# A change to a kernel

A Trainium2 kernel in raw Bass. Each change is traced through the code before it is run; then its result is given, and at the end why.

## The inputs

From the reference program:

~~~python
D_MODEL = 2048
BATCH = 1
SEQ = 256
DEPTH = 1
HEAD_DIM = 128
N_HEAD_SLOTS = 8
DILATED_GROUPS = ((128, 1), (512, 4), (2048, 16))
N_GROUPS = len(DILATED_GROUPS)
ATTN_WIDTH = N_HEAD_SLOTS * HEAD_DIM
POOL_WINDOWS = (2, 4, 8, 16)
N_POOL_GROUPS = len(POOL_WINDOWS)
POOL_WIDTH = D_MODEL // 2
POOL_GROUP = POOL_WIDTH // N_POOL_GROUPS
N_BRANCHES = 2
SPLIT_SIZES = (N_GROUPS * ATTN_WIDTH,
               N_GROUPS * ATTN_WIDTH,
               N_GROUPS * ATTN_WIDTH,
               ATTN_WIDTH,
               POOL_WIDTH,
               POOL_WIDTH,
               N_BRANCHES * D_MODEL)
IN_WIDTH = sum(SPLIT_SIZES)
DEEPNORM_ALPHA = (2.0 * DEPTH) ** 0.25
DEEPNORM_BETA = (8.0 * DEPTH) ** -0.25
LN_EPS = 1e-5
NEG_INF = -1e30
kernel_name = "hybrid_dilated_attn_pool_gated_deepnorm"
_drawn_inputs = setup_inputs
def setup_inputs(seed: int = 0) -> dict:
    key = jax.random.key(seed)
    ks = jax.random.split(key, 11)
    f32 = jnp.float32
    x = jax.random.normal(ks[0], (BATCH, SEQ, D_MODEL), f32)
    w_in = jax.random.normal(ks[1], (DEPTH, D_MODEL, IN_WIDTH), f32) * D_MODEL ** -0.5
    b_gate = jax.random.normal(ks[2], (DEPTH, N_BRANCHES * D_MODEL), f32) * 0.02
    w_pool = jax.random.normal(ks[3], (DEPTH, N_POOL_GROUPS, POOL_GROUP, POOL_GROUP), f32) * POOL_GROUP ** -0.5
    pool_scale = 1.0 + 0.02 * jax.random.normal(ks[4], (DEPTH, POOL_WIDTH), f32)
    w_proj_attn = jax.random.normal(ks[5], (DEPTH, ATTN_WIDTH, D_MODEL), f32) * ATTN_WIDTH ** -0.5 * DEEPNORM_BETA
    w_proj_pool = jax.random.normal(ks[6], (DEPTH, POOL_WIDTH, D_MODEL), f32) * POOL_WIDTH ** -0.5 * DEEPNORM_BETA
    w_out = jax.random.normal(ks[7], (DEPTH, D_MODEL, D_MODEL), f32) * D_MODEL ** -0.5 * DEEPNORM_BETA
    ln_gamma = 1.0 + 0.02 * jax.random.normal(ks[8], (DEPTH, D_MODEL), f32)
    ln_beta = 0.02 * jax.random.normal(ks[9], (DEPTH, D_MODEL), f32)
    return {"x": x, "w_in": w_in, "b_gate": b_gate, "w_pool": w_pool, "pool_scale": pool_scale,
            "w_proj_attn": w_proj_attn, "w_proj_pool": w_proj_pool, "w_out": w_out,
            "ln_gamma": ln_gamma, "ln_beta": ln_beta}
def setup_inputs(seed=0):
    import zlib
    import numpy as np
    out = dict(_drawn_inputs(seed))
    spreads = {}
    factors = {'b_gate': 8.0,
     'pool_scale': 8.0,
     'w_proj_attn': 3.109,
     'ln_gamma': 2.862,
     'ln_beta': 2.783}
    for name, (base, spread) in spreads.items():
        noise = np.random.default_rng([zlib.crc32(name.encode()), seed]).standard_normal(out[name].shape)
        drawn = base * np.exp(spread * noise) if base else spread * noise
        out[name] = __import__('jax').numpy.asarray(drawn.astype(out[name].dtype))
    for name, factor in factors.items():
        out[name] = (out[name] * factor).astype(out[name].dtype)
    return out
~~~

## The kernel

This version passes the check below. Parts that the changes do not touch are left out, as marked.

~~~python
from contextlib import ExitStack
import numpy as np
import concourse.bass as bass
from concourse import mybir
F32 = mybir.dt.float32
F32R = mybir.dt.float32r
ALU = mybir.AluOpType
ACT = mybir.ActivationFunctionType
P = 128
SEQ = 256
D_MODEL = 2048
HEADS = 8
HEAD_DIM = 128
DILATED = ((128, 1), (512, 4), (2048, 16))
GROUPS = len(DILATED)
POOL_WINDOWS = (2, 4, 8, 16)
POOL_GROUP = 256
POOL_WIDTH = D_MODEL // 2
POOL_TILES = POOL_WIDTH // P
# ... lines 20 to 25 left out
TT = SEQ // P
KT = D_MODEL // P
OT = D_MODEL // P
HALF = KT // 2
CHUNK = KT * P
RING = 3
AHEAD = 2
# ... lines 33 to 35 left out
ABREAST = RING
SIDE_BY_SIDE = 6
BY_CHUNK = 3
# ... lines 39 to 46 stand in the diff
    return -(-GROUPS * (h + 1) // V_GROUP)
def has_values(h):
    return groups_by(h) > groups_by(h - 1)
# ... lines 50 to 59 left out
START = [sum(a_chunks(h) for h in range(before)) for before in range(A_STEPS + 1)]
POOL_MAP = START[A_STEPS]
BANKED = [A_BANKED * h + (j if j < QK else max(j - (a_chunks(h) - A_BANKED), QK))
          for h in range(A_STEPS) for j in range(a_chunks(h))]
def value_runs(group):
    first = group * V_GROUP % V_TILES
    fits = min(V_GROUP, V_TILES - first)
    runs = [(0, first, fits)] + ([(fits, 0, V_GROUP - fits)] if fits < V_GROUP else [])
    return [tuple(P * tile for tile in run) for run in runs]
B_FIRST = POOL_MAP + 1
# ... lines 70 to 76 stand in the diff
FROM = 1
SCORES_AFTER, SOFTMAX_SUM = QK, QK + 1
VALUE_PARTS = [TT * sum(len(value_runs(g)) for g in range(before)) for before in range(groups_by(A_STEPS - 1) + 1)]
# ... lines 80 to 84 left out
assert all(dilation % TT == 0 for _, dilation in DILATED[1:])
TOKENS = np.arange(SEQ).reshape(P, TT).T.reshape(-1)
def banked(n, j):
# ... lines 88 to 95 stand in the diff
        def sem(name):
            return ctx.enter_context(nc.semaphore(name))
        def psum(name, shape):
            return ctx.enter_context(nc.psum_tensor(name, shape, F32))
# ... lines 100 to 103 left out
        def place(at, items):
            made = []
            for name, shape, dt in items:
                made.append(nc.alloc_sbuf_tensor_at(name, [P] + shape, dt, offset=at))
                at += 4 * int(np.prod(shape))
            return at, made
# ... lines 110 to 122 left out
        at, (ya,) = place(at_ya, [("ya", [HEADS, 2, SEQ], F32R)])
        at_p = at
        at, (p_hi, p_lo) = place(at_p, [("p_hi", [POOL_TILES, SEQ], F32R),
                                        ("p_lo", [POOL_TILES, SEQ], F32R)])
        at_szp = at + skew
        at, (szp, corr, gate_f, th_gate, gate, mixed_f, sum_f) = place(at_szp, [
            ("szp", [POOL_TILES, SEQ], F32), ("corr", [2, SEQ], F32), ("gate_f", [2, SEQ], F32),
            ("th_gate", [2, SEQ], F32), ("gate", [2, SEQ], F32), ("mixed_f", [SEQ], F32),
            ("sum_f", [SEQ], F32)])
        at_phase = at
# ... lines 133 to 142 left out
        _, (first_raw,) = place(at_ya + 2048, [("first_raw", [KT * PIECE_COLS], F32)])
        assert at_ya + 2048 + KT * PIECE_COLS * 4 <= at_phase
        _, (zeros,) = place(at_ya, [("zeros", [512], F32R)])
        end_b, (yp, merged) = place(at_phase + (base - at_phase) % LINE, [
# ... lines 147 to 152 stand in the diff
        _, (shift_rows, row_parts) = place(at_szp, [
            ("shift_rows", [TT, P], F32R), ("row_parts", [D_MODEL], F32R)])
# ... lines 155 to 172 stand in the diff
            return (value_ps, mixed_ps)[t] if c % 2 == 0 else attn_ps[:, (2 + t) * 512:(3 + t) * 512]
        HALF_BLOCK = BLOCK // 2
        def last_sum(h):
# ... lines 176 to 180 left out
        tail_landed = sem("tail_landed")
        piece_hi_done = sem("piece_hi_done")
        piece_lo_done = sem("piece_lo_done")
        raw_landed = [sem(f"raw_landed{s}") for s in range(RING)]
# ... lines 185 to 187 left out
        hi_split = sem("hi_split")
        lo_split = sem("lo_split")
        chunk_done = sem("chunk_done")
        act_evac = sem("act_evac")
# ... lines 192 to 197 stand in the diff
        rows_merged = sem("rows_merged")
        merged_turned = sem("merged_turned")
# ... lines 200 to 212 left out
        mixed_free = sem("mixed_free")
        y_split = sem("y_split")
        pool_split = sem("pool_split")
        pool_ready = sem("pool_ready")
        yp_f_ready = sem("yp_f_ready")
        yp_hi_done = sem("yp_hi_done")
        yp_split = sem("yp_split")
        merged_split = sem("merged_split")
# ... lines 221 to 235 left out
        block = ctx.enter_context(nc.Block())
# ... lines 237 to 254 left out
            return k + 1 if q == 0 else PIECES[0][1] + q
        def parts_done(n, q):
# ... lines 257 to 262 stand in the diff
        def _(sp):
            def load(slot, chunk):
                sp.dma_start(w_raw[:, slot, :], stream_d[chunk, :, :]).then_inc(raw_landed[slot], 16)
            for q, (before, upto) in enumerate(PIECES):
                lies = slice(P * before * PIECE_COLS, P * upto * PIECE_COLS)
                sp.dma_start(piece_raw(q), first_d[lies].rearrange("(p c) -> p c", p=P)).then_inc(piece_landed[q], 16)
            for slot in range(RING):
                load(slot, RING + slot)
# ... lines 271 to 277 stand in the diff
                    sp.dma_start(w_raw[:, j, :],
# ... lines 279 to 285 stand in the diff
                t, cols = n // BLOCKS, slice(n % BLOCKS * BLOCK, (n % BLOCKS + 1) * BLOCK)
                sp.dma_start(out_d[t, :, cols], res[:, t, cols]).then_inc(out_landed, 16)
            sp.wait_ge(out_landed, 16 * TT * BLOCKS)
        @block.tensor
        def _(pe):
            mm, turn = nc.tensor.matmul, nc.tensor.transpose
            def product(out, a_hi, a_lo, b_hi, b_lo, first=True, last=True):
                mm(out, a_hi, b_hi, start=first, stop=False)
                mm(out, a_hi, b_lo, start=False, stop=False)
                return mm(out, a_lo, b_hi, start=False, stop=last)
            def k_tiles(slot, ks, moving, lo_count=None):
                for k in ks:
                    bank, tile, first, last = moving(k)
# ... lines 299 to 445 left out
            for i in range(A_STEPS - 1):
                head(i, i == 0)
# ... lines 448 to 498 stand in the diff
                    pe.wait_ge(rows_added, TT * (c - 2) + t + 1)
                return product(block_sum(c, t)[:, :], merged[:, k, 0, tokens], merged[:, k, 1, tokens],
                               out_weights(n, 0)[:, cols], out_weights(n, 1)[:, cols], k == 0, k == KT - 1)
            pe.wait_ge(merged_split, 2 * (BLOCKS - 1))
            for n in range(C_FIRST, CHUNKS - BLOCK_CHUNKS):
                if n == C_FIRST + BLOCK_CHUNKS - 1:
# ... lines 505 to 511 stand in the diff
                if n == C_FIRST:
                    turn_merged(BLOCKS - 1)
# ... lines 514 to 520 stand in the diff
                pe.wait_ge(rows_added, (TT + 2, TT * 3)[h])
                for k in range(KT):
                    n, kk = CHUNKS - BLOCK_CHUNKS + k // BLOCK_KT, k % BLOCK_KT
                    cols = slice(kk * BLOCK + h * HALF_BLOCK, kk * BLOCK + (h + 1) * HALF_BLOCK)
                    done = product(last_sum(h), merged[:, k, 0, P:SEQ], merged[:, k, 1, P:SEQ],
                                   out_weights(n, 0)[:, cols], out_weights(n, 1)[:, cols], k == 0, k == KT - 1)
                done.then_inc(last_rows_done, 1)
# ... lines 528 to 530 left out
            turn(value_ps[0:ROWS, 0:P], shift_parts[:, 1, 0:ROWS], ident[:, :]).then_inc(row_turned, 1)
# ... lines 532 to 537 left out
        def _(act):
# ... lines 539 to 542 left out
            def split_hi(n, j, i, per):
                landed(act, n, j, i, per)
                if n or j >= RING or per:
                    act.wait_ge(chunk_done, FROM + n + j - AHEAD + i * per)
                for half in range(2):
                    hi_part((n + j) % RING, half)
# ... lines 549 to 578 left out
            def head(i, first):
                for j in range(a_chunks(i)):
# ... lines 581 to 591 left out
                    if j in (z_attn_at(i), z_pool_at(i)):
                        act.wait_ge(proj_free, FROM + banked(n, 0) + 1)
                        z = int(j == z_pool_at(i))
                        activation(th_gate[:, z, :], gate_f[:, z, :], ACT.Tanh, scale=0.5).then_inc(tanh_done, 1)
            def mix_correction(i):
                act.wait_ge(mixed_ready, i + 1)
                activation(mixed_corr[:, :], mixed_ps[:, SEQ:2 * SEQ], ACT.Copy).then_inc(mixed_corr_done, 1)
            for i in range(A_STEPS - 1):
                head(i, i == 0)
                mix_correction(i)
# ... lines 602 to 653 stand in the diff
                activation(last_hi[:, cols], w_raw[:, (CHUNKS - 1) % RING, cols], ACT.Copy).then_inc(hi_split, 1)
            activation(rstd[:, 4:5], ident[:, 0:1], ACT.Sqrt)
# ... lines 656 to 659 left out
            activation(shift_rows[0:ROWS, 1, :], value_ps[0:ROWS, 0:P], ACT.Copy).then_inc(shift_rows_ready, 1)
        @block.vector
        def _(dve):
            tt, ts = nc.vector.tensor_tensor, nc.vector.tensor_scalar
            stt, copy = nc.vector.scalar_tensor_tensor, nc.vector.tensor_copy
            class Chain:
                count, per, i = 0, 0, 0
                def ready(self):
                    dve.wait_ge(vec, self.count + (self.i * self.per if self.per else 0))
                def add(self, ins):
                    ins.then_inc(vec, 1)
                    self.count += 1
                def link(self, ins):
                    self.add(ins)
                    self.ready()
# ... lines 675 to 681 left out
            def split_lo(n, j, i, per):
                slot = (n + j) % RING
                for half in range(2):
                    dve.wait_ge(hi_split, 2 * (n + j) + half + 1 + i * (2 * per))
                    lo_part(slot, half)
# ... lines 687 to 810 left out
            def gated_mix(i):
                dve.wait_ge(mixed_corr_done, i + 1)
                tt(mixed_f[:, :], mixed_ps[:, 0:SEQ], mixed_corr[:, :], ALU.add).then_inc(mixed_free, 1)
                dve.wait_ge(mixed_free, FROM + i + 1)
# ... lines 815 to 817 left out
                head(i, i == 0)
                gated_mix(i)
# ... lines 820 to 860 stand in the diff
                    tiles = slice(4 * b + 2 * m, 4 * b + 2 * m + 2)
# ... lines 862 to 881 stand in the diff
                    op0=ALU.mult, op1=ALU.add).then_inc(rows_added, 1)
            def statistics(c, t):
                dve.wait_ge(rows_added, TT * c + t + 1)
                chain.add(nc.vector.bn_stats(stats[:, t, c, :], res[:, t, c * BLOCK:(c + 1) * BLOCK]))
            def times_gamma(c, t):
                at = res[:, t, c * BLOCK:(c + 1) * BLOCK]
                chain.add(tt(at, at, gamma[:, c * BLOCK:(c + 1) * BLOCK], ALU.mult))
            def last_half(h):
                cols = slice((BLOCKS - 1) * BLOCK + h * HALF_BLOCK, (BLOCKS - 1) * BLOCK + (h + 1) * HALF_BLOCK)
                at = res[:, 1, cols]
                dve.wait_ge(last_rows_done, h + 1)
                stt(out=at, in0=at, scalar=ALPHA, in1=last_sum(h), op0=ALU.mult, op1=ALU.add).then_inc(rows_added, 1)
                dve.wait_ge(rows_added, TT * (BLOCKS - 1) + 1 + h + 1)
# ... lines 895 to 913 left out
            def normalise_here(t, c):
# ... lines 915 to 918 left out
                stt(out=at, in0=at, scalar=rstd[:, 2 + t:3 + t], in1=shifted[:, c % 2, :],
                    op0=ALU.mult, op1=ALU.add).then_inc(out_ready, 1)
            def normalise_rows(t, c):
                dve.wait_ge(norm_shift_ready, c)
                at = res[:, t, c * BLOCK:(c + 1) * BLOCK]
                stt(out=at, in0=at, scalar=rstd[:, 2 + t:3 + t], in1=norm_shift(c)[:, :],
                    op0=ALU.mult, op1=ALU.add).then_inc(out_ready, 1)
            def split_rows():
                chain.link(copy(rows_hi[0:ROWS, :].bitcast(F32R), rows[0:ROWS, :]))
                chain.link(ts(rows_signed[0:ROWS, :], rows_hi[0:ROWS, :], row_kind[0:ROWS, 1:2], None, ALU.mult))
                stt(out=row_parts[0:ROWS, :], in0=rows[0:ROWS, :], scalar=row_kind[0:ROWS, 0:1],
                    in1=rows_signed[0:ROWS, :], op0=ALU.mult, op1=ALU.add).then_inc(rows_split, 1)
            chain.link(nc.vector.memset(shift_parts[:, :, :], 1.0))
            for e in range(OT - 1):
                if e == 0:
# ... lines 934 to 951 stand in the diff
                    for t in range(TT):
                        statistics(c, t)
# ... lines 954 to 982 left out
        parts = []
# ... lines 984 to 987 left out
        rows.append(np.concatenate(parts, axis=1))
    return np.ascontiguousarray(np.stack(rows, axis=1))
# ... lines 990 to 1002 left out
def _stream(w_in, w_pool, w_proj_attn, w_proj_pool, w_out):
    cols = _tiles(w_in)
    qkv = GROUPS * HEADS
    z_attn, u_pool, z_pool = 3 * qkv, 3 * qkv + HEADS, 3 * qkv + HEADS + POOL_TILES
    gates = z_pool + POOL_TILES
    stream = np.empty((CHUNKS, P, CHUNK), np.float32)
# ... lines 1009 to 1021 left out
        n += a_chunks(h)
    stream[n] = w_pool.reshape(4, 2, P, POOL_GROUP).transpose(2, 0, 1, 3).reshape(P, CHUNK)
# ... lines 1024 to 1036 stand in the diff
    return np.concatenate([np.concatenate([part[:, before:upto].reshape(P, -1) for part in parts], axis=1).reshape(-1)
                           for before, upto in PIECES])
def kernel(x, w_in, b_gate, w_pool, pool_scale, w_proj_attn, w_proj_pool, w_out, ln_gamma, ln_beta):
# ... lines 1040 to 1042 left out
    w_in, b_gate, w_pool, pool_scale, w_proj_attn, w_proj_pool, w_out, ln_gamma, ln_beta = (
        np.asarray(a)[0] for a in (w_in, b_gate, w_pool, pool_scale, w_proj_attn, w_proj_pool, w_out,
                                   ln_gamma, ln_beta))
    coef, inv = _pool_tables()
    stream = _stream(w_in, w_pool, w_proj_attn, w_proj_pool, w_out)
    arrays = {
# ... lines 1049 to 1056 stand in the diff
        "row_kind": np.array([(0, 1), (1, -1), (0, 1), (0, 1), (1, -1)], np.float32),
        "identity": np.eye(P, dtype=np.float32),
        "mask": _mask(),
# ... lines 1060 to 1073 left out
~~~

## The check

Each version is built for the chip and then run in the instruction-level simulator with its race detector on. The run must end, and the outputs must be finite and agree with the reference within bounds. A version can fail by a data race, a semaphore race, a deadlock, NaN or inf, wrong values, a read of memory that it has not written, or a refusal by the build. The simulator fills memory that was never written with NaN and refuses most reads of bytes that still belong to an earlier tile. The race detector takes semaphore waits and drains, with what follows from them, as order. Queue order serves between TensorE's matmuls and transposes, except in the row-tile case below; on another engine it does not order a compute instruction's write after an earlier compute instruction's read, whatever the distance. It also counts as data races, when nothing orders them, two engines on one PSUM bank and 32-partition quadrant, reads included; two matmuls from different row tiles of one tiling mode into one bank and quadrant; and two Pool instructions in which different Q7 cores both read or both write the same 16 partitions, the cores being counted from each operand's start partition. A wait on an engine's compute instruction covers its earlier compute instructions. Most reads of SBUF or PSUM bytes last written under another tensor's name are refused, padding included.

## Change 1, to the kernel above

~~~diff
--- before.py
+++ after.py
@@ -39,8 +39,10 @@
 APART = (ABREAST - 1, ABREAST)
 PIECE_COLS = SEQ + ABREAST * P
 A_STEPS = HEADS
-GATE_CHUNKS, PROJ_CHUNKS = 4, 2
-SUMS = 2 * (GATE_CHUNKS + PROJ_CHUNKS)
+PATTERNS = ('CCCCCSCC', 'CCSCSCSC', 'CCSCSCSC', 'CCSCSCSC')
+GATES = len(PATTERNS)
+PAIRS = KT // 2
+PROJ_CHUNKS = 2
 QK, V_GROUP, V_CHUNKS, V_TILES = 2 * GROUPS, 4, 4, 6
 A_BANKED = QK + 3
 def groups_by(h):
@@ -70,7 +72,7 @@
 BLOCK = 512
 ROWS = 5
 BLOCKS = D_MODEL // BLOCK
-C_FIRST = B_FIRST + BLOCKS * SUMS
+C_FIRST = B_FIRST + GATES * PAIRS + 2 * BLOCKS * PROJ_CHUNKS
 CHUNKS = C_FIRST + OT
 BLOCK_CHUNKS = OT // BLOCKS
 BLOCK_KT = KT // BLOCK_CHUNKS
@@ -88,8 +90,29 @@
     return BANKED[n + j]
 def bank_of(n, j):
     return BANKED[n + j] % 2
-def sum_at(b, kind):
-    return B_FIRST + b * SUMS + (0, GATE_CHUNKS, 2 * GATE_CHUNKS, 2 * GATE_CHUNKS + PROJ_CHUNKS)[kind]
+COMBINED = max(row.count("S") for row in PATTERNS)
+def pairs_of(g):
+    row, seven = PATTERNS[g], PAIRS - COMBINED
+    kept = [pair for pair in range(PAIRS) if pair not in range(seven, seven + row.count("S"))]
+    made = list(range(seven, seven + row.count("S")))
+    return [(letter == "S", made.pop(0) if letter == "S" else kept.pop(0)) for letter in row]
+def gate_chunk(g):
+    return B_FIRST + g // 2 * (2 * PAIRS + 4 * PROJ_CHUNKS) + g % 2 * PAIRS
+def proj_chunk(b, side):
+    return gate_chunk(b // 2 * 2 + 1) + PAIRS + (b % 2 * 2 + side) * PROJ_CHUNKS
+WHOLE, RAW, SUMS = range(3)
+def b_items():
+    kinds = {n: (WHOLE,) for n in range(CHUNKS)}
+    for g in range(GATES):
+        kinds.update({gate_chunk(g) + p: (RAW, SUMS) for p, (seven, _) in enumerate(pairs_of(g)) if seven})
+    return [(kind, n) for n in range(CHUNKS) for kind in kinds[n]]
+ITEMS = b_items()
+ITEM = [next(i for i, (_, of) in enumerate(ITEMS) if of == n) for n in range(CHUNKS)] + [len(ITEMS)]
+C_ITEM = ITEM[C_FIRST]
+def sevens(i):
+    return sum(kind == SUMS for kind, _ in ITEMS[:i])
+def sevens_end(g):
+    return max(ITEM[gate_chunk(g) + p] for p, (seven, _) in enumerate(pairs_of(g)) if seven) + 2
 def layer_kernel(nc, first_d, x_d, stream_d, bias_d, scale_d, gamma_d, rows_d, row_kind_d, ident_d, mask_d,
                  coef_d, inv_d, beta_d, out_d):
     with ExitStack() as ctx:
@@ -147,6 +170,11 @@
             ("yp", [POOL_TILES, 2, SEQ], F32R), ("merged", [OT, 2, SEQ], F32R)])
         _, (yp_f,) = place(end_b - 2 * 2 * SEQ * 4, [("yp_f", [2, 2 * SEQ], F32)])
         _, (res,) = place(at_p, [("res", [TT, D_MODEL], F32)])
+        _, (gate_rows,) = place(at_p, [("gate_rows", [2, 2, TT, BLOCK], F32)])
+        at_merged = end_b - OT * 2 * SEQ * 4
+        _, (x_f, s_f) = place(at_merged, [("x_f", [COMBINED * 2, SEQ], F32), ("s_f", [4, COMBINED, P], F32)])
+        _, (x_sums,) = place(at_merged + OT * SEQ * 4, [("x_sums", [4, COMBINED, 2, P], F32R)])
+        assert 4 * COMBINED * 2 * P * 4 <= OT * SEQ * 4 - 2 * 2 * SEQ * 4
         _, (gamma, rows) = place(at_ya, [("gamma", [D_MODEL], F32), ("rows", [D_MODEL], F32)])
         _, (rows_hi, rows_signed) = place(at_phase, [
             ("rows_hi", [D_MODEL], F32), ("rows_signed", [D_MODEL], F32)])
@@ -155,18 +183,27 @@
         _, (last_hi, last_lo, beta, shifted) = place(base, [
             ("last_hi", [CHUNK], F32R), ("last_lo", [CHUNK], F32R), ("beta", [D_MODEL], F32),
             ("shifted", [2, BLOCK], F32)])
-        _, (gate_rows, bias_rows) = place(at_szp, [
-            ("gate_rows", [2, TT, BLOCK], F32), ("bias_rows", [2, 2, BLOCK], F32)])
-        assert at_szp + 4 * (2 * TT * BLOCK + 2 * 2 * BLOCK) <= at_phase
+        at_bias = at_szp + POOL_TILES * SEQ * 4
+        _, (bias_rows,) = place(at_bias, [("bias_rows", [2, 2, BLOCK], F32)])
+        assert at_bias + 4 * 2 * 2 * BLOCK <= at_phase
         assert max(end_a, end_b) <= nc.sbuf_usable_end, (end_a, end_b, nc.sbuf_usable_end)
         proj_ps = psum("proj_ps", [P, 2, 512])
         attn_ps = psum("attn_ps", [P, 4 * 512])
         value_ps = psum("value_ps", [P, 512])
         mixed_ps = psum("mixed_ps", [P, 512])
         v_ps = (attn_ps[:, 1536:1536 + V_GROUP * P], value_ps[:, 0:V_GROUP * P])
-        def part_sum(kind, t):
-            return (proj_ps[:, t, :], (value_ps, mixed_ps)[t][:, :], attn_ps[:, t * 512:(t + 1) * 512],
-                    attn_ps[:, (2 + t) * 512:(3 + t) * 512])[kind]
+        def low_bank(n):
+            return proj_ps[:, n, :] if n < 2 else (value_ps, mixed_ps)[n - 2][:, :]
+        def high_bank(n):
+            return attn_ps[:, n * 512:(n + 1) * 512]
+        def gate_sum(g, t, n):
+            return (low_bank, high_bank)[g % 2](2 * n + t)
+        def seven_sum(g, n):
+            return (high_bank, low_bank)[g % 2](n)
+        def proj_sum(b, side, t):
+            if side == 0:
+                return low_bank(t)
+            return (low_bank, high_bank)[b % 2](2 + t)
         def turned_rows(m):
             return attn_ps[:, m * 512:(m + 1) * 512]
         def block_sum(c, t):
@@ -192,6 +229,11 @@
         tanh_done = sem("tanh_done")
         proj_free = sem("proj_free")
         bias_landed = [sem(f"bias_landed{s}") for s in range(2)]
+        combos_made = sem("combos_made")
+        combos_hi_done = sem("combos_hi_done")
+        combos_split = sem("combos_split")
+        sums_ready = sem("sums_ready")
+        sevens_added = sem("sevens_added")
         gate_biased = sem("gate_biased")
         gate_tanh = sem("gate_tanh")
         rows_gated = sem("rows_gated")
@@ -257,6 +299,10 @@
             return q * ABREAST + n + 1 if q < BY_CHUNK else BY_CHUNK * (ABREAST - 1) + q + 1
         def apart(j):
             return attn_ps[:, (j - APART[0]) * 512:(j - APART[0] + 1) * 512]
+        def half_cols(kind, half):
+            if kind == RAW:
+                return slice(BLOCK * (half + 1), BLOCK * (2 * half + 2))
+            return slice(half * HALF * P, (half + 1) * HALF * P)
         def landed(eng, n, j, i, per):
             eng.wait_ge(raw_landed[(n + j) % RING], 16 * ((n + j) // RING) + i * (16 * per // RING))
         @block.sync
@@ -271,7 +317,7 @@
             for dst, src in ((mask[:, :, :], mask_d), (ident[:, :], ident_d), (coef[:, :], coef_d),
                              (pool_scale[:, :], scale_d), (inv[:, :, :], inv_d)):
                 sp.dma_start(dst, src).then_inc(consts_landed, 16)
-            whole = (CHUNKS - RING) // RING
+            whole = B_FIRST // RING
             with sp.Fori(1, whole) as i:
                 for j in range(RING):
                     sp.wait_ge(lo_split, i * (2 * RING) + 2 * (j + 1))
@@ -279,7 +325,7 @@
                                  stream_d[bass.ds(i * RING + (RING + j), 1), :, :]
                                  .rearrange("a p n -> (a p) n")).then_inc(raw_landed[j], 16)
             for n in range(RING * (whole + 1), CHUNKS):
-                sp.wait_ge(lo_split, 2 * (n - RING + 1))
+                sp.wait_ge(lo_split, 2 * ITEM[n - RING + 1])
                 load(n % RING, n)
             for n in range(TT * BLOCKS):
                 sp.wait_ge(out_ready, n + 1)
@@ -448,51 +494,112 @@
             head(A_STEPS - 1, False)
             pool_map()
             mix(A_STEPS - 1)
-            def token_sums(b, kind):
-                stationary, k_of = ((xt, KT), (xt, KT), (ya, HALF), (yp, HALF))[kind]
-                for c in range(k_of // BLOCK_KT):
-                    n = sum_at(b, kind) + c
+            def weights(i, block):
+                cols = slice(block * BLOCK, (block + 1) * BLOCK)
+                return w_hi[:, i % RING, cols], w_lo[:, i % RING, cols]
+            def activations(k, t):
+                tokens = slice(t * P, (t + 1) * P)
+                return xt[:, k, 0, tokens], xt[:, k, 1, tokens]
+            def combo(c, pair):
+                s = pair - (PAIRS - COMBINED)
+                return x_sums[:, c - 1, s, 0, :], x_sums[:, c - 1, s, 1, :]
+            def whole_pair(g, p, pair):
+                i = ITEM[gate_chunk(g) + p]
+                for a in range(2):
+                    pe.wait_ge(lo_split, 2 * i + a + 1)
+                    for n in range(2):
+                        if g == 0 and p == 0 and a == 0 and n == 1:
+                            pe.wait_ge(mixed_free, FROM + A_STEPS)
+                        for t in range(TT):
+                            done = product(gate_sum(g, t, n), *activations(2 * pair + a, t),
+                                           *weights(i, (1 - n, 2 + n)[a]),
+                                           p == 0 and a == 0, p == PAIRS - 1 and a == 1)
+                done.then_inc(chunk_done, 1)
+            def seven_products(g, p, pair, first, last):
+                i, k = ITEM[gate_chunk(g) + p], 2 * pair
+                pe.wait_ge(lo_split, 2 * i + 1)
+                product(seven_sum(g, 0), *activations(k, 0), *weights(i, 1), first, last)
+                pe.wait_ge(lo_split, 2 * i + 2)
+                product(gate_sum(g, 0, 0), *activations(k + 1, 0), *weights(i, 2), False, False)
+                product(gate_sum(g, 0, 1), *combo(4, pair), *weights(i, 3), False, False).then_inc(chunk_done, 1)
+                i += 1
+                pe.wait_ge(lo_split, 2 * i + 1)
+                product(seven_sum(g, 2), *combo(3, pair), *weights(i, 0), first, last)
+                product(seven_sum(g, 3), *combo(1, pair), *weights(i, 1), first, last)
+                pe.wait_ge(lo_split, 2 * i + 2)
+                product(gate_sum(g, 1, 0), *activations(k + 1, 1), *weights(i, 2), False, False)
+                product(seven_sum(g, 1), *combo(2, pair), *weights(i, 3), first, last).then_inc(chunk_done, 1)
+            def gate_block(g):
+                pairs = pairs_of(g)
+                made = [pair for seven, pair in pairs if seven]
+                for p, (seven, pair) in enumerate(pairs):
+                    if not seven:
+                        whole_pair(g, p, pair)
+                        if p == 0 and g == 2:
+                            turn_merged(1)
+                        continue
+                    if pair == made[0]:
+                        if g == 0:
+                            pe.wait_ge(combos_split, 1)
+                            pe.wait_ge(yp_f_ready, POOL_TILES // 2)
+                        elif g % 2 == 1:
+                            pe.wait_ge(gate_biased, 4 * g)
+                        else:
+                            pe.wait_ge(rows_gated, TT * 2 * g)
+                            pe.wait_ge(merged_split, 2 * g)
+                    seven_products(g, p, pair, pair == made[0], pair == made[-1])
+            def proj_block(b, side):
+                stationary = (ya, yp)[side]
+                for c in range(PROJ_CHUNKS):
+                    i = ITEM[proj_chunk(b, side) + c]
                     for kk in range(BLOCK_KT):
-                        k, cols = c * BLOCK_KT + kk, slice(kk * BLOCK, (kk + 1) * BLOCK)
+                        k = c * BLOCK_KT + kk
                         if kk % 2 == 0:
-                            pe.wait_ge(lo_split, 2 * n + kk // 2 + 1)
+                            pe.wait_ge(lo_split, 2 * i + kk // 2 + 1)
                         for t in range(TT):
                             tokens = slice(t * P, (t + 1) * P)
-                            done = product(part_sum(kind, t), stationary[:, k, 0, tokens], stationary[:, k, 1, tokens],
-                                           w_hi[:, n % RING, cols], w_lo[:, n % RING, cols], k == 0, k == k_of - 1)
+                            done = product(proj_sum(b, side, t), stationary[:, k, 0, tokens],
+                                           stationary[:, k, 1, tokens], *weights(i, kk), k == 0, k == HALF - 1)
                     done.then_inc(chunk_done, 1)
-                    if kind == 0 and c == 0 and b > 0:
+                    if b % 2 == 1 and side == 0 and c == 0:
                         turn_merged(b - 1)
             def turn_merged(b):
                 pe.wait_ge(rows_merged, TT * (b + 1))
+                pe.wait_ge(gate_biased, 4 * (b // 2 * 2 + 2))
+                pe.wait_ge(merged_split, 2 * b)
                 for m in range(2):
                     for f in range(2):
                         for t in range(TT):
                             cols = slice((2 * m + f) * P, (2 * m + f + 1) * P)
                             done = turn(turned_rows(m)[:, f * SEQ + t * P:f * SEQ + (t + 1) * P],
-                                        gate_rows[:, 0, t, cols], ident[:, :])
+                                        gate_rows[:, 0, b % 2, t, cols], ident[:, :])
                     done.then_inc(merged_turned, 1)
             pe.wait_ge(proj_free, FROM + A_STEPS * A_BANKED)
-            for b in range(BLOCKS):
-                pe.wait_ge(gate_biased, 2 * TT * b)
-                token_sums(b, 0)
-                if b == 0:
-                    pe.wait_ge(mixed_free, FROM + A_STEPS)
-                token_sums(b, 1)
-                if b == 0:
-                    pe.wait_ge(y_split, HEADS)
-                    pe.wait_ge(yp_split, POOL_TILES // 2)
-                pe.wait_ge(merged_split, 2 * b)
-                token_sums(b, 2)
-                pe.wait_ge(rows_gated, 2 * TT * b)
-                token_sums(b, 3)
+            for q in range(2):
+                if q == 1:
+                    pe.wait_ge(rows_gated, TT * 3)
+                gate_block(2 * q)
+                pe.wait_ge(sevens_added, 4 * (2 * q + 1))
+                gate_block(2 * q + 1)
+                pe.wait_ge(sevens_added, 4 * (2 * q + 2))
+                for b in (2 * q, 2 * q + 1):
+                    if b == 0:
+                        pe.wait_ge(y_split, HEADS)
+                    if b % 2 == 1:
+                        pe.wait_ge(rows_gated, TT * (2 * b - 1))
+                    proj_block(b, 0)
+                    if b == 0:
+                        pe.wait_ge(yp_split, POOL_TILES // 2)
+                    if b % 2 == 1:
+                        pe.wait_ge(gate_biased, 4 * (2 * q + 2))
+                    proj_block(b, 1)
             def out_weights(n, part):
-                return (last_hi, last_lo)[part][:, :] if n == CHUNKS - 1 else (w_hi, w_lo)[part][:, n % RING, :]
+                return (last_hi, last_lo)[part][:, :] if n == CHUNKS - 1 else (w_hi, w_lo)[part][:, ITEM[n] % RING, :]
             def out_products(n, kk, t):
                 c, k = (n - C_FIRST) // BLOCK_CHUNKS, (n - C_FIRST) % BLOCK_CHUNKS * BLOCK_KT + kk
                 cols, tokens = slice(kk * BLOCK, (kk + 1) * BLOCK), slice(t * P, (t + 1) * P)
                 if k == 0 and c == 0:
-                    pe.wait_ge(gate_biased, 2 * TT * BLOCKS)
+                    pe.wait_ge(rows_gated, 2 * TT * (BLOCKS - 1))
                 if k == 0 and c == 1:
                     pe.wait_ge(rows_gated, 2 * TT * BLOCKS)
                 if k == 0 and c >= 2:
@@ -505,7 +612,7 @@
                     pe.wait_ge(merged_split, 2 * BLOCKS)
                 for kk in range(BLOCK_KT):
                     if kk % 2 == 0:
-                        pe.wait_ge(lo_split, 2 * n + kk // 2 + 1)
+                        pe.wait_ge(lo_split, 2 * ITEM[n] + kk // 2 + 1)
                     for t in range(TT):
                         done = out_products(n, kk, t)
                 done.then_inc(chunk_done, 1)
@@ -514,7 +621,7 @@
             for n in range(CHUNKS - BLOCK_CHUNKS, CHUNKS):
                 for kk in range(BLOCK_KT):
                     if kk % 2 == 0:
-                        pe.wait_ge(lo_split, 2 * n + kk // 2 + 1)
+                        pe.wait_ge(lo_split, 2 * ITEM[n] + kk // 2 + 1)
                     done = out_products(n, kk, 0)
             done.then_inc(first_rows_done, 1)
             for h in range(2):
@@ -602,52 +709,66 @@
             head(A_STEPS - 1, False)
             split_hi(POOL_MAP, AHEAD, 0, 0)
             act.wait_ge(chunk_done, FROM + POOL_MAP + 1)
-            act.dma_start(res[:, :, :], x_d).then_inc(tail_landed, 16)
             mix_correction(A_STEPS - 1)
-            for g in range(POOL_TILES // 2):
-                act.wait_ge(yp_f_ready, g + 1)
-                activation(yp[:, 2 * g:2 * g + 2, 0, :],
-                           yp_f[:, g % 2, :].rearrange("p (m s) -> p m s", m=2), ACT.Copy).then_inc(yp_hi_done, 1)
+            def yp_hi_parts():
+                for g in range(POOL_TILES // 2):
+                    act.wait_ge(yp_f_ready, g + 1)
+                    activation(yp[:, 2 * g:2 * g + 2, 0, :],
+                               yp_f[:, g % 2, :].rearrange("p (m s) -> p m s", m=2), ACT.Copy).then_inc(yp_hi_done, 1)
+            def combo_hi_parts():
+                act.wait_ge(combos_made, 4)
+                activation(x_sums[:, :, :, 0, :].rearrange("p c s t -> p (c s) t"),
+                           s_f[:, :, :, :].rearrange("p c s t -> p (c s) t"), ACT.Copy).then_inc(combos_hi_done, 1)
+            def hi_parts(i):
+                kind, n = ITEMS[i]
+                if kind != SUMS:
+                    act.wait_ge(raw_landed[n % RING], 16 * (n // RING))
+                act.wait_ge(chunk_done, FROM + i - AHEAD)
+                for half in range(2):
+                    if kind == SUMS:
+                        act.wait_ge(sums_ready, 2 * sevens(i) + half + 1)
+                    cols = half_cols(kind, half)
+                    activation(w_hi[:, i % RING, cols], w_raw[:, n % RING, cols], ACT.Copy).then_inc(hi_split, 1)
             def load_bias(b):
                 act.dma_start(bias_rows[:, b % 2, :, :], bias_d[b, :, :, :]).then_inc(bias_landed[b % 2], 16)
-            def gate_tanhs(b, g):
-                for t in range(TT):
-                    act.wait_ge(gate_biased, (2 * b + g) * TT + t + 1)
-                    activation(gate_rows[:, g, t, :], gate_rows[:, g, t, :], ACT.Tanh, scale=0.5).then_inc(gate_tanh, 1)
+            def gate_tanhs(g):
+                for n in range(2):
+                    for t in range(TT):
+                        act.wait_ge(gate_biased, 4 * g + 2 * n + t + 1)
+                        at = gate_rows[:, g % 2, n, t, :]
+                        activation(at, at, ACT.Tanh, scale=0.5).then_inc(gate_tanh, 1)
             def merged_hi_parts(b):
                 for m in range(2):
                     act.wait_ge(merged_turned, 2 * b + m + 1)
                     activation(merged[:, 4 * b + 2 * m:4 * b + 2 * m + 2, 0, :],
                                turned_rows(m).rearrange("p (f s) -> p f s", f=2),
                                ACT.Copy, scale=0.5).then_inc(merged_hi_done, 1)
-            for b in range(2):
-                load_bias(b)
-            for b in range(BLOCKS):
-                for j in range(SUMS):
-                    split_hi(sum_at(b, 0) + j, AHEAD, 0, 0)
-                    if j == 1 and b > 0:
-                        merged_hi_parts(b - 1)
-                    if j == GATE_CHUNKS:
-                        gate_tanhs(b, 0)
-                    if j == 2 * GATE_CHUNKS:
-                        gate_tanhs(b, 1)
-                        if b + 2 < BLOCKS:
-                            load_bias(b + 2)
-            act.wait_ge(chunk_done, FROM + C_FIRST)
+            for i in range(B_FIRST, C_ITEM):
+                hi_parts(i + AHEAD)
+                if i == B_FIRST:
+                    combo_hi_parts()
+                if i == B_FIRST + 1:
+                    yp_hi_parts()
+                    for g in range(2):
+                        load_bias(g)
+                for g in range(GATES):
+                    if i == ITEM[gate_chunk(g) + PAIRS]:
+                        gate_tanhs(g)
+                        if g + 2 < GATES:
+                            load_bias(g + 2)
+                for b in range(BLOCKS - 1):
+                    if i == ITEM[proj_chunk(b, 1) + PROJ_CHUNKS + 1]:
+                        merged_hi_parts(b)
+            act.wait_ge(chunk_done, FROM + C_ITEM)
             act.dma_start(gamma[:, :], gamma_d).then_inc(tail_landed, 16)
             act.dma_start(beta[:, :], beta_d).then_inc(tail_landed, 16)
             act.dma_start(rows[0:ROWS, :], rows_d).then_inc(tail_landed, 16)
             act.dma_start(row_kind[0:ROWS, 0:2], row_kind_d).then_inc(tail_landed, 16)
-            whole = (OT - AHEAD) // RING
-            for j in range(RING):
-                split_hi(C_FIRST, j + AHEAD, 0, 0)
-                if j == 1:
+            for e in range(OT - 1 - AHEAD):
+                hi_parts(C_ITEM + e + AHEAD)
+                if e == 1:
                     merged_hi_parts(BLOCKS - 1)
-            with act.Fori(1, whole) as i:
-                for j in range(RING):
-                    split_hi(C_FIRST, j + AHEAD, i, RING)
-            for e in range(whole * RING + AHEAD, OT - 1):
-                split_hi(C_FIRST, e, 0, 0)
+                    act.dma_start(res[:, :, :], x_d).then_inc(tail_landed, 16)
             landed(act, CHUNKS - 1, 0, 0, 0)
             for half in range(2):
                 cols = slice(half * HALF * P, (half + 1) * HALF * P)
@@ -820,41 +941,93 @@
             head(A_STEPS - 1, False)
             split_lo(POOL_MAP, AHEAD, 0, 0)
             gated_mix(A_STEPS - 1)
-            chain.per = 0
-            for g in range(POOL_TILES // 2):
-                if g < POOL_TILES // 2 - 1:
-                    dve.wait_ge(pool_ready, g + 1)
-                else:
-                    dve.wait_ge(chunk_done, FROM + POOL_MAP + 1)
+            def gated_pool():
+                for g in range(POOL_TILES // 2):
+                    if g < POOL_TILES // 2 - 1:
+                        dve.wait_ge(pool_ready, g + 1)
+                    else:
+                        dve.wait_ge(chunk_done, FROM + POOL_MAP + 1)
+                    if g >= 2:
+                        dve.wait_ge(yp_split, g - 1)
+                    tt(yp_f[:, g % 2, :], attn_ps[:, g * 512:(g + 1) * 512],
+                       szp[:, 2 * g:2 * g + 2, :].rearrange("p a s -> p (a s)"), ALU.mult).then_inc(yp_f_ready, 1)
+                    if g % 2 == 1:
+                        for b in (g - 1, g):
+                            dve.wait_ge(yp_hi_done, b + 1)
+                            tt(yp[:, 2 * b:2 * b + 2, 1, :], yp_f[:, b % 2, :].rearrange("p (m s) -> p m s", m=2),
+                               yp[:, 2 * b:2 * b + 2, 0, :].bitcast(F32), ALU.subtract).then_inc(yp_split, 1)
+            def make_combos():
+                tiles = slice(KT - 2 * COMBINED, KT)
+                chain.link(tt(x_f[:, :, :], xt[:, tiles, 0, :].bitcast(F32), xt[:, tiles, 1, :].bitcast(F32), ALU.add))
+                quarters = x_f[:, :, :].rearrange("p (s a) (t c) -> p a t s c", a=2, t=2)
+                a11, a12, a21, a22 = quarters[:, 0, 0], quarters[:, 1, 0], quarters[:, 0, 1], quarters[:, 1, 1]
+                tt(s_f[:, 0, :, :], a21, a22, ALU.add).then_inc(combos_made, 1)
+                tt(s_f[:, 2, :, :], a11, a21, ALU.subtract).then_inc(combos_made, 1)
+                dve.wait_ge(combos_made, 1)
+                tt(s_f[:, 1, :, :], s_f[:, 0, :, :], a11, ALU.subtract).then_inc(combos_made, 1)
+                dve.wait_ge(combos_made, 3)
+                tt(s_f[:, 3, :, :], a12, s_f[:, 1, :, :], ALU.subtract).then_inc(combos_made, 1)
+            def combo_lo_parts():
+                dve.wait_ge(combos_hi_done, 1)
+                tt(x_sums[:, :, :, 1, :].rearrange("p c s t -> p (c s) t"),
+                   s_f[:, :, :, :].rearrange("p c s t -> p (c s) t"),
+                   x_sums[:, :, :, 0, :].rearrange("p c s t -> p (c s) t").bitcast(F32),
+                   ALU.subtract).then_inc(combos_split, 1)
+            def lo_parts(i):
+                kind, n = ITEMS[i]
+                for half in range(2):
+                    dve.wait_ge(hi_split, 2 * i + half + 1)
+                    cols = half_cols(kind, half)
+                    tt(w_lo[:, i % RING, cols], w_raw[:, n % RING, cols], w_hi[:, i % RING, cols].bitcast(F32),
+                       ALU.subtract).then_inc(lo_split, 1)
+                if kind == RAW:
+                    sum_weights(i)
+            def sum_weights(i):
+                raw = w_raw[:, ITEMS[i][1] % RING, :].rearrange("p (b c) -> p b c", c=BLOCK)
+                t3, t1, t4, t2 = (raw[:, block, :] for block in range(4))
+                dve.wait_ge(lo_split, 2 * i + 2)
+                chain.add(tt(t1, t3, t1, ALU.subtract))
+                tt(t3, t2, t3, ALU.subtract).then_inc(sums_ready, 1)
+                chain.ready()
+                chain.link(tt(t2, t2, t1, ALU.subtract))
+                tt(t4, t4, t2, ALU.subtract).then_inc(sums_ready, 1)
+            def add_sevens(g):
+                at = gate_rows[:, g % 2, :, :, :]
+                e11, e21, e12, e22 = at[:, 0, 0, :], at[:, 0, 1, :], at[:, 1, 0, :], at[:, 1, 1, :]
+                first, second = bias_rows[:, g % 2, 0, :], bias_rows[:, g % 2, 1, :]
+                dve.wait_ge(bias_landed[g % 2], 16 * (g // 2 + 1))
                 if g >= 2:
-                    dve.wait_ge(yp_split, g - 1)
-                tt(yp_f[:, g % 2, :], attn_ps[:, g * 512:(g + 1) * 512],
-                   szp[:, 2 * g:2 * g + 2, :].rearrange("p a s -> p (a s)"), ALU.mult).then_inc(yp_f_ready, 1)
-                if g % 2 == 1:
-                    for b in (g - 1, g):
-                        dve.wait_ge(yp_hi_done, b + 1)
-                        tt(yp[:, 2 * b:2 * b + 2, 1, :], yp_f[:, b % 2, :].rearrange("p (m s) -> p m s", m=2),
-                           yp[:, 2 * b:2 * b + 2, 0, :].bitcast(F32), ALU.subtract).then_inc(yp_split, 1)
-            def add_bias(b, g):
-                dve.wait_ge(chunk_done, FROM + sum_at(b, g + 1))
-                dve.wait_ge(bias_landed[b % 2], 16 * (b // 2 + 1))
-                if b > 0:
-                    dve.wait_ge(merged_turned, 2 * b)
+                    dve.wait_ge(merged_turned, 2 * g)
+                chain.add(tt(second, second, first, ALU.subtract))
+                dve.wait_ge(chunk_done, FROM + sevens_end(g))
+                tt(e11, seven_sum(g, 0), first, ALU.add).then_inc(sevens_added, 1)
+                dve.wait_ge(sevens_added, 4 * g + 1)
+                tt(e12, seven_sum(g, 1), e11, ALU.add).then_inc(sevens_added, 1)
+                chain.ready()
+                tt(e22, seven_sum(g, 3), second, ALU.add).then_inc(sevens_added, 1)
+                dve.wait_ge(sevens_added, 4 * g + 2)
+                tt(e21, seven_sum(g, 2), e12, ALU.add).then_inc(sevens_added, 1)
+                dve.wait_ge(sevens_added, 4 * g + 4)
+                chain.add(tt(e12, e12, e22, ALU.add))
+                chain.link(tt(e22, e22, e21, ALU.add))
+            def add_gate_sums(g):
+                dve.wait_ge(chunk_done, FROM + ITEM[gate_chunk(g) + PAIRS])
+                for n in range(2):
+                    for t in range(TT):
+                        at = gate_rows[:, g % 2, n, t, :]
+                        tt(at, gate_sum(g, t, n), at, ALU.add).then_inc(gate_biased, 1)
+            def times_gate(b, side):
+                dve.wait_ge(chunk_done, FROM + ITEM[proj_chunk(b, side) + PROJ_CHUNKS])
+                dve.wait_ge(gate_tanh, 4 * (b // 2 * 2 + side + 1))
                 for t in range(TT):
-                    tt(gate_rows[:, g, t, :], part_sum(g, t), bias_rows[:, b % 2, g, :],
-                       ALU.add).then_inc(gate_biased, 1)
-            def times_gate(b, g):
-                dve.wait_ge(chunk_done, FROM + (sum_at(b, 3) if g == 0 else sum_at(b + 1, 0)))
-                dve.wait_ge(gate_tanh, (2 * b + g + 1) * TT)
-                for t in range(TT):
-                    at = gate_rows[:, g, t, :]
-                    stt(out=at, in0=at, scalar=1.0, in1=part_sum(2 + g, t),
+                    at = gate_rows[:, side, b % 2, t, :]
+                    stt(out=at, in0=at, scalar=1.0, in1=proj_sum(b, side, t),
                         op0=ALU.add, op1=ALU.mult).then_inc(rows_gated, 1)
             def branches_summed(b):
                 for t in range(TT):
                     dve.wait_ge(rows_gated, 2 * TT * b + TT + t + 1)
-                    tt(gate_rows[:, 0, t, :], gate_rows[:, 0, t, :], gate_rows[:, 1, t, :],
-                       ALU.add).then_inc(rows_merged, 1)
+                    at = gate_rows[:, 0, b % 2, t, :]
+                    tt(at, at, gate_rows[:, 1, b % 2, t, :], ALU.add).then_inc(rows_merged, 1)
             def merged_lo_parts(b):
                 for m in range(2):
                     dve.wait_ge(merged_hi_done, 2 * b + m + 1)
@@ -862,20 +1035,27 @@
                     stt(out=merged[:, tiles, 1, :], in0=turned_rows(m).rearrange("p (f s) -> p f s", f=2), scalar=0.5,
                         in1=merged[:, tiles, 0, :].bitcast(F32), op0=ALU.mult,
                         op1=ALU.subtract).then_inc(merged_split, 1)
-            for b in range(BLOCKS):
-                for j in range(SUMS):
-                    if j == 0 and b > 0:
-                        times_gate(b - 1, 1)
-                        branches_summed(b - 1)
-                    if j == GATE_CHUNKS:
-                        add_bias(b, 0)
-                    if j == 2 * GATE_CHUNKS:
-                        add_bias(b, 1)
-                    if j == 2 * GATE_CHUNKS + PROJ_CHUNKS:
-                        times_gate(b, 0)
-                    split_lo(sum_at(b, 0) + j, AHEAD, 0, 0)
-                    if j == 1 and b > 0:
-                        merged_lo_parts(b - 1)
+            for i in range(B_FIRST, C_ITEM):
+                for g in range(GATES):
+                    if i == sevens_end(g):
+                        add_sevens(g)
+                    if i == ITEM[gate_chunk(g) + PAIRS]:
+                        add_gate_sums(g)
+                for b in range(BLOCKS):
+                    for side in range(2):
+                        if i == ITEM[proj_chunk(b, side) + PROJ_CHUNKS]:
+                            times_gate(b, side)
+                            if side == 1:
+                                branches_summed(b)
+                lo_parts(i + AHEAD)
+                if i == B_FIRST:
+                    make_combos()
+                if i == B_FIRST + 1:
+                    combo_lo_parts()
+                    gated_pool()
+                for b in range(BLOCKS - 1):
+                    if i == ITEM[proj_chunk(b, 1) + PROJ_CHUNKS + 1]:
+                        merged_lo_parts(b)
             def add_rows(c, t):
                 at = res[:, t, c * BLOCK:(c + 1) * BLOCK]
                 stt(out=at, in0=at, scalar=ALPHA, in1=block_sum(c, t)[:, :],
@@ -934,18 +1114,18 @@
                     times_gate(BLOCKS - 1, 1)
                     branches_summed(BLOCKS - 1)
                 if e + AHEAD < OT - 1:
-                    split_lo(C_FIRST, e + AHEAD, 0, 0)
+                    lo_parts(C_ITEM + e + AHEAD)
                 if e == 1:
                     merged_lo_parts(BLOCKS - 1)
                 if e + AHEAD == OT - 1:
                     for half in range(2):
                         cols = slice(half * HALF * P, (half + 1) * HALF * P)
-                        dve.wait_ge(hi_split, 2 * (CHUNKS - 1) + half + 1)
+                        dve.wait_ge(hi_split, 2 * ITEM[CHUNKS - 1] + half + 1)
                         tt(last_lo[:, cols], w_raw[:, (CHUNKS - 1) % RING, cols], last_hi[:, cols].bitcast(F32),
                            ALU.subtract).then_inc(lo_split, 1)
                 if e % BLOCK_CHUNKS == BLOCK_CHUNKS - 1:
                     c = e // BLOCK_CHUNKS
-                    dve.wait_ge(chunk_done, FROM + C_FIRST + e + 1)
+                    dve.wait_ge(chunk_done, FROM + C_ITEM + e + 1)
                     dve.wait_ge(tail_landed, 16 * 5)
                     for t in range(TT):
                         add_rows(c, t)
@@ -1024,13 +1204,16 @@
     n += 1
     def by_columns(w):
         return w.reshape(-1, BLOCK_KT, P, BLOCKS, BLOCK).transpose(3, 0, 2, 1, 4).reshape(BLOCKS, -1, P, CHUNK)
-    halves = [w_in[:, (gates + g * OT) * P:(gates + (g + 1) * OT) * P] for g in range(2)]
-    parts = [by_columns(w) for w in (*halves, w_proj_attn, w_proj_pool)]
-    for b in range(BLOCKS):
-        for part in parts:
-            stream[n:n + len(part[b])] = part[b]
-            n += len(part[b])
-    stream[n:] = by_columns(w_out).reshape(OT, P, CHUNK)
+    for g in range(GATES):
+        first = gates * P + g % 2 * D_MODEL + g // 2 * 2 * BLOCK
+        quarters = w_in[:, first:first + 2 * BLOCK].reshape(PAIRS, 2, P, 2, BLOCK)
+        for p, (_, pair) in enumerate(pairs_of(g)):
+            of = quarters[pair]
+            stream[gate_chunk(g) + p] = np.concatenate([of[0, :, 1], of[0, :, 0], of[1, :, 0], of[1, :, 1]], axis=1)
+    for side, part in enumerate(by_columns(w) for w in (w_proj_attn, w_proj_pool)):
+        for b in range(BLOCKS):
+            stream[proj_chunk(b, side):proj_chunk(b, side) + PROJ_CHUNKS] = part[b]
+    stream[C_FIRST:] = by_columns(w_out).reshape(OT, P, CHUNK)
     return stream
 def _first(xt, stream):
     parts = [xt.transpose(1, 0, 2)] + [stream[n].reshape(P, KT, P) for n in range(ABREAST)]
@@ -1049,8 +1232,8 @@
         "first": _first(x.T.reshape(KT, P, SEQ), stream),
         "x_rows": x.reshape(TT, P, D_MODEL).transpose(1, 0, 2),
         "weights": stream,
-        "gate_bias": np.broadcast_to(b_gate.reshape(2, BLOCKS, BLOCK).transpose(1, 0, 2)[:, None],
-                                     (BLOCKS, P, 2, BLOCK)),
+        "gate_bias": np.broadcast_to(b_gate.reshape(2, 2, 2, BLOCK).transpose(1, 0, 2, 3).reshape(GATES, 1, 2, BLOCK),
+                                     (GATES, P, 2, BLOCK)),
         "pool_scale": pool_scale.reshape(POOL_TILES, P).T,
         "gamma_row": ln_gamma.reshape(1, D_MODEL).repeat(P, axis=0),
         "rows": np.stack([ln_gamma, ln_gamma, ln_gamma, ln_beta, ln_beta]),
~~~

### Trace

1. The hunks, in order.
   - Constants: `PATTERNS`, `GATES`=4, `PAIRS`=8; `SUMS` is redefined as an item kind. `C_FIRST` becomes B_FIRST + 32 + 16.
   - Helpers: `pairs_of`, `gate_chunk`, `proj_chunk`, `ITEMS`, `ITEM`, `C_ITEM`, `sevens_end`.
   - SBUF: `gate_rows` moves to `at_p`; `x_f`, `s_f`, `x_sums` go in merged's bytes; `bias_rows` is placed at `at_bias`.
   - PSUM: `low_bank`/`high_bank` give four banks each. Five new semaphores.
   - Sync: the loop ends at B_FIRST // RING; later waits count items.
   - PE: `whole_pair`, `seven_products`, `proj_block`, `turn_merged` and their waits.
   - ACT: `hi_parts`, `combo_hi_parts`, a later `res` load.
   - DVE: `make_combos`, `lo_parts`, `sum_weights`, `add_sevens`, `add_gate_sums`; `chain.per = 0` goes.
   - Host: stream order and bias shape.

2. Counts. Heads 0,1,2,4,5,6 carry values, so the A chunks are 8·9 + 6·4 = 96; POOL_MAP=96, B_FIRST=97, C_FIRST=145, CHUNKS=161. `gate_chunk` gives 97, 105, 121, 129; `proj_chunk` gives 113..119 and 137..143 in twos. S occurs 1+3+3+3=10 times, so C_ITEM=155. For g=0, p=5 is chunk 102: RAW item 102, SUMS item 103, `sevens_end`=104, and gate 1 begins at item 106. For g=1 the sevens are 108/109, 111/112, 114/115, and projections begin at 117. PE issues one increment per whole chunk and two per seven, in item order. The numbering agrees.

3. Loads. `whole`=32; with an exclusive end, i=31, j=2 loads chunk 98, and the tail starts at 99. Chunk 105 waits for `2 * ITEM[103]` = 208, every half through SUMS item 103, before overwriting slot 0, which held chunk 102. Raw slots go by chunk and split slots by item. `hi_parts(i)` waits for FROM+i-2, the completion of item i-3, the last user of slot i%3. These close.

4. Space. `gate_rows` is 2·2·2·512·4 = 16384 bytes, exactly `p_hi` plus `p_lo`, which the pool map has finished with. `bias_rows` takes 8192 of the 10240 bytes behind `szp`. In merged's 32768 bytes, `x_f` and `s_f` take 0..12288, `x_sums` 16384..28672 and `yp_f` 28672..32768. Merged for b=2 reaches `x_sums` only after gate 3. No overlap in time.

5. Algebra. The stream blocks are B12, B11, B21, B22. Whole pairs use `(1 - n, 2 + n)[a]`, which matches. RAW splits blocks 1, 2, 3 and gives A11·B11, A12·B21, S4·B22. The sums leave T1 in block 1, T3 in block 0, T2 in block 3 and B21−T2 in block 2. `add_sevens` gives e12 = P1+P6+P5+second bias and e22 = P1+P6+P7+P5+second bias; e21 = P1+P6+P7+first bias. With the direct products these are the Winograd results. Values would be right if every read sees its intended bytes.

6. Combos on DVE. `x_f` is linked before its readers. `s_f` 1 waits for `combos_made` 1, and `s_f` 3 waits for 3. ACT waits for 4, DVE for `combos_hi_done`, PE for `combos_split`. Closed by those waits.

7. `sum_weights(102)`, slot 0. After `dve.wait_ge(lo_split, 2 * i + 2)` = 206, both lo halves have read w_raw, and ACT's hi reads precede them. Then:
   `chain.add(tt(t1, t3, t1, ALU.subtract))` reads block 0 and block 1 and writes block 1.
   `tt(t3, t2, t3, ALU.subtract).then_inc(sums_ready, 1)` reads block 3 and block 0 and writes block 0.
   Does something stand between the first one's read of `t3` and the second one's write of it? `chain.add` only does `ins.then_inc(vec, 1)` and raises its count; the wait is in `ready`, which `add` does not call. `chain.ready()` comes one line later, after the write has been issued. The check says queue order on an engine other than TensorE does not order a write after an earlier read. Both accesses name columns 0..511 of w_raw slot 0 on all partitions. This is an unordered write after read, followed to a fault.

8. Can an outside wait cover it? The first instruction signals only `vec`, and no wait of any kind stands between the two instructions. The Trainium skill's VectorE page describes a start gap between held operations but warns that the DRAIN is no data-visibility fence and that an unheld next operation starts earlier; here both instructions have the same partitions, so nothing makes the second a held one. The code elsewhere waits for just such hazards: `yp_split, g - 1` before `yp_f` is rewritten, and `lo_split, 2 * i + 2` at the head of this function. It does not close.

9. The rest of `sum_weights`: T2 is made after `chain.ready()`, linked, then `t4` reads it. `chain.ready()` covers the T1 instruction. The T3 instruction reads `t2`, which the T2 instruction overwrites; `chain.ready()` waits on `vec`, and the T3 instruction signals `sums_ready`, not `vec`. That is a second write after read with no wait covering it.

10. `add_sevens(0)` at i=104. The waits on `sevens_added` 1, 2 and 4 order e11, e12, e21. Its ending is
    `chain.add(tt(e12, e12, e22, ALU.add))` and then `chain.link(tt(e22, e22, e21, ALU.add))`.
    The second overwrites e22, which the first reads, and `link` waits only after issue. This is the same kind of fault, met later.

11. PSUM and cross-engine waits. Gate 0 sevens take the high banks after `yp_f_ready` 4; gate 1 takes them after `sevens_added` 4, and its sevens take the low banks after `gate_biased` 4. Projection b=0 follows `sevens_added` 8; b=1 side 0 waits for `rows_gated` 2, and side 1 takes high banks 2 and 3 after `gate_biased` 8. `turn_merged(0)` needs `rows_merged` 2, which DVE makes at i=121, before PE reaches the turn after item 121. No bank is shared early.

12. Deadlock. At i=104 DVE waits for item 103, already split at i=101. ACT's SUMS hi for item 103 needs `sums_ready` 1 and 2 from `lo_parts(102)`, one turn earlier. The tanhs at 106 need only DVE's sums at 106, made before `lo_parts(108)`. No cycle appears. The `res` load follows `merged_turned` 8, so PE has read the last `gate_rows`. Whether the removed `chain.per = 0` mattered lies in omitted lines; every printed use has `per` at 0.

13. Weighing. Layout, counts and algebra hold. The first fault in program order is in `sum_weights(102)`: block 0 of the raw weights is overwritten by a DVE instruction that nothing orders after its predecessor's read. It is on every schedule and recurs for all ten sevens, with the T2 and e22 overwrites behind it. In simulated time the values would probably come out right, so the forecast is a report from the race detector: a data race on SBUF.

Verdict before the run: it fails with a data race (chance of passing: 6 in 100).

### Result

The version deadlocked.

~~~text
DeadlockException: Deadlock detected!
simulate(): machine quiescent with 16 timeline(s) still parked — deadlock:
  core 0 I-257: parked on SemWait { wait: SyncWait { sync_type: semaphore, id: 119, ant_name: Some("lo_split"), wait_mode: sem_ge_imm, wait_value: Some(298), wait_reg: None }, receive_overhead_ns: 0 }
  core 0 I-5041: parked on SemWait { wait: SyncWait { sync_type: semaphore, id: 130, ant_name: Some("sevens_added"), wait_mode: sem_ge_imm, wait_value: Some(16), wait_reg: None }, receive_overhead_ns: 12 }
  core 0 I-6787: parked on SemWait { wait: SyncWait { sync_type: semaphore, id: 131, ant_name: Some("gate_biased"), wait_mode: sem_ge_imm, wait_value: Some(13), wait_reg: None }, receive_overhead_ns: 8 }
  core 0 I-8530: parked on SemWait { wait: SyncWait { sync_type: semaphore, id: 135, ant_name: Some("merged_turned"), wait_mode: sem_ge_imm, wait_value: Some(6), wait_reg: None }, receive_overhead_ns: 7 }
[cut]
~~~

## Trying a fix

`merged_turned` 6 is the wait of `add_sevens(3)`: `2 * g`. Only `turn_merged(2)` raises that count from 4 to 6, and it is called inside `proj_block(3, 0)`. PE gets there after `sevens_added` 16, where it is parked; `add_sevens(3)` must supply 13 to 16. ACT's `gate_tanhs(3)` needs `gate_biased` 13, and SP's `lo_split` 298 also needs the stopped DVE. The added line `dve.wait_ge(merged_turned, 2 * g)` closes the cycle. Gates 2 and 3 both need only blocks 0 and 1 turned, a count of 4; `turn_merged(1)` itself follows `rows_merged` 4, so block sums have read the second half. Moving the turn earlier would lack its data. Steps 7, 9 and 10 found separate unordered overwrites in `sum_weights` and `add_sevens`; waits are supplied there too.

~~~diff
--- before.py
+++ after.py
@@ -987,7 +987,7 @@
                 t3, t1, t4, t2 = (raw[:, block, :] for block in range(4))
                 dve.wait_ge(lo_split, 2 * i + 2)
-                chain.add(tt(t1, t3, t1, ALU.subtract))
+                chain.link(tt(t1, t3, t1, ALU.subtract))
                 tt(t3, t2, t3, ALU.subtract).then_inc(sums_ready, 1)
-                chain.ready()
+                dve.wait_ge(sums_ready, 2 * sevens(i) + 1)
                 chain.link(tt(t2, t2, t1, ALU.subtract))
                 tt(t4, t4, t2, ALU.subtract).then_inc(sums_ready, 1)
@@ -998,5 +998,5 @@
                 dve.wait_ge(bias_landed[g % 2], 16 * (g // 2 + 1))
                 if g >= 2:
-                    dve.wait_ge(merged_turned, 2 * g)
+                    dve.wait_ge(merged_turned, 4)
                 chain.add(tt(second, second, first, ALU.subtract))
                 dve.wait_ge(chunk_done, FROM + sevens_end(g))
@@ -1009,5 +1009,5 @@
                 tt(e21, seven_sum(g, 2), e12, ALU.add).then_inc(sevens_added, 1)
                 dve.wait_ge(sevens_added, 4 * g + 4)
-                chain.add(tt(e12, e12, e22, ALU.add))
+                chain.link(tt(e12, e12, e22, ALU.add))
                 chain.link(tt(e22, e22, e21, ALU.add))
             def add_gate_sums(g):
~~~

`turn_merged(1)` runs after the first pair of gate 2, so a count of 4 arrives before either `add_sevens(2)` or `add_sevens(3)` needs it, and the cycle opens. The `sums_ready` wait asks for 1, 3, 5 and so on, each given by the instruction just issued, so it cannot hang. No space or total changes. The risk is a fault in the tail, which the failing run never reached, or in lines left out; the printed counts and banks there agree. Chance of passing: 82 in 100.

The patched version passed the check.

The run confirms that a count of 4 opens the cycle; the patched version was not run on a chip. The patch cures the deadlock and keeps the change whole. The two `chain.link` hunks and the `sums_ready` wait order overwrites inside the Vector engine. That they were needed is not proven.

## Why change 1 failed

The deciding rule comes from the code: the count that a wait asks for must not depend on an instruction behind that wait. Before the change, `add_bias(b, g)` also waited for a count of twice its index, but `token_sums(b, 0)` turned block `b - 1` right after its first chunk, ahead of anything that needed `add_bias(b, g)`. The change works through the blocks in pairs and indexes the wait by gate, which broke that match of index and count. A chip would hang too; the Trainium skill's page on debugging hangs names unsatisfiable semaphore waits as a cause.

The trace in hindsight. Step 12 went wrong with "No cycle appears": it tried only i=104 and the tanhs at 106. Step 10 followed `add_sevens(0)`, where `if g >= 2:` is false, and step 11 counted only `turn_merged(0)`. No step put g=3 into the wait. Listing the turn sites (after item 121, after gate 2's first pair, inside `proj_block(3, 0)`, after chunk `C_FIRST`) would have shown it.

Steps 7, 8, 9, 10 and 13 claimed races at `tt(t3, t2, t3, ...)`, at the T2 overwrite and at e22. The printed code shows no wait there, but the printed part of the first run's message reports a deadlock and no race, and the patched version has waits at all three places. The forecast in step 13 and the verdict, a report of a data race, was wrong. In each pair the later instruction also reads the bytes that it overwrites; whether that matters to the check is not settled by the runs, and they settle nothing about the chip.

To carry over. When work is reordered and a wait's value grows with a loop index, put every index in, the last included, find the instruction that makes that count, and check that its engine does not first wait, directly or through another engine, for something behind this wait.
